# Moving the first Strassen-Winograd weight sum of each gate/up pair from VectorE to accumulating GpSimd DMAs, with the other weight sums reordered

A Trainium2 kernel in raw Bass, reviewed for correctness before it was run.

## The reference

~~~python
import math
import jax, jax.numpy as jnp
from jax import lax
import numpy as np
D_MODEL = 1024
BATCH = 1
SEQ = 512
DEPTH = 1
DEC_BATCH = 8
DEC_SEQ = 4
PAST_LEN = 2048
PAGE_SIZE = 128
N_HEADS = 8
N_KV_HEADS = 2
HEAD_DIM = 64
GQA_GROUP = N_HEADS // N_KV_HEADS
D_ATTN = N_HEADS * HEAD_DIM
D_CONV = D_MODEL - D_ATTN
D_MIX = D_ATTN + D_CONV
D_KV = N_KV_HEADS * HEAD_DIM
D_IN = D_ATTN + 2 * D_KV + 3 * D_CONV
CONV_WIDTH = 3
WINDOW = 128
BLOCK = 128
N_META = 16
N_BUCKETS = 32
MAX_DISTANCE = 128
D_FF = 2816
DN_ALPHA = (2 * DEPTH) ** 0.25
DN_BETA = (8 * DEPTH) ** -0.25
LN_EPS = 1e-5
kernel_name = "hymba_swa_shortconv_macaron_deepnorm_step"
def layer_norm(x, g, b):
    xf = x.astype(jnp.float32)
    mu = jnp.mean(xf, axis=-1, keepdims=True)
    var = jnp.mean(jnp.square(xf - mu), axis=-1, keepdims=True)
    y = (xf - mu) * lax.rsqrt(var + LN_EPS) * g.astype(jnp.float32) + b.astype(jnp.float32)
    return y.astype(x.dtype)
def swiglu(x, wg, wu, wd):
    return (jax.nn.silu(x @ wg) * (x @ wu)) @ wd
def t5_bucket(d):
    d = jnp.maximum(d, 0)
    max_exact = N_BUCKETS // 2
    df = jnp.maximum(d, 1).astype(jnp.float32)
    large = max_exact + (jnp.log(df / max_exact) / math.log(MAX_DISTANCE / max_exact)
                         * (N_BUCKETS - max_exact)).astype(jnp.int32)
    large = jnp.minimum(large, N_BUCKETS - 1)
    return jnp.where(d < max_exact, d, large)
def rel_bias_heads(d, rel_tab):
    b = rel_tab[t5_bucket(d)].astype(jnp.float32)
    b = jnp.moveaxis(b, -1, 0)
    return b.reshape((N_KV_HEADS, GQA_GROUP) + d.shape)
def sink_softmax(s, sink):
    sk = sink.astype(jnp.float32).reshape(N_KV_HEADS, GQA_GROUP, 1, 1)
    m = jnp.maximum(jnp.max(s, axis=-1, keepdims=True), sk)
    p = jnp.exp(s - m)
    return p / (jnp.sum(p, axis=-1, keepdims=True) + jnp.exp(sk - m))
def project(x, w):
    z = x @ w
    cuts = [D_ATTN, D_ATTN + D_KV, D_ATTN + 2 * D_KV,
            D_ATTN + 2 * D_KV + D_CONV, D_ATTN + 2 * D_KV + 2 * D_CONV]
    q, k, v, bg, cg, h = jnp.split(z, cuts, axis=-1)
    lead = x.shape[:-1]
    q = q.reshape(lead + (N_HEADS, HEAD_DIM))
    k = k.reshape(lead + (N_KV_HEADS, HEAD_DIM))
    v = v.reshape(lead + (N_KV_HEADS, HEAD_DIM))
    return q, k, v, bg, cg, h
def swa_prompt(q, k, v, sink, rel_tab):
    B, L = q.shape[0], q.shape[1]
    pad = (-L) % BLOCK
    nb = (L + pad) // BLOCK
    padf = lambda t: jnp.pad(t, ((0, 0), (pad, 0), (0, 0), (0, 0)))
    qb = padf(q).reshape(B, nb, BLOCK, N_KV_HEADS, GQA_GROUP, HEAD_DIM)
    kb = padf(k).reshape(B, nb, BLOCK, N_KV_HEADS, HEAD_DIM)
    vb = padf(v).reshape(B, nb, BLOCK, N_KV_HEADS, HEAD_DIM)
    def band(t):
        prev = jnp.pad(t, ((0, 0), (1, 0), (0, 0), (0, 0), (0, 0)))[:, :nb]
        return jnp.concatenate([prev, t], axis=2)
    kk, vv = band(kb), band(vb)
    s = jnp.einsum('bnqkgd,bnskd->bnkgqs', qb, kk).astype(jnp.float32) * (HEAD_DIM ** -0.5)
    qi = jnp.arange(BLOCK)
    sj = jnp.arange(2 * BLOCK)
    d = qi[:, None] + BLOCK - sj[None, :]
    key_idx = (jnp.arange(nb)[:, None] - 1) * BLOCK + sj[None, :]
    valid = ((d >= 0) & (d <= WINDOW))[None] & (key_idx >= pad)[:, None, :]
    s = jnp.where(valid[None, :, None, None], s + rel_bias_heads(d, rel_tab), -jnp.inf)
    p = sink_softmax(s, sink).astype(vv.dtype)
    o = jnp.einsum('bnkgqs,bnskd->bnqkgd', p, vv).reshape(B, nb * BLOCK, D_ATTN)[:, pad:]
    return o, k[:, -WINDOW:], v[:, -WINDOW:]
def swa_sample(q, k, v, k_buf, v_buf, sink, rel_tab):
    B, T = q.shape[0], q.shape[1]
    W = k_buf.shape[1]
    kk = jnp.concatenate([k_buf.astype(k.dtype), k], axis=1)
    vv = jnp.concatenate([v_buf.astype(v.dtype), v], axis=1)
    qg = q.reshape(B, T, N_KV_HEADS, GQA_GROUP, HEAD_DIM)
    s = jnp.einsum('btkgd,bskd->bkgts', qg, kk).astype(jnp.float32) * (HEAD_DIM ** -0.5)
    d = jnp.arange(T)[:, None] + W - jnp.arange(W + T)[None, :]
    valid = (d >= 0) & (d <= WINDOW)
    s = jnp.where(valid, s + rel_bias_heads(d, rel_tab), -jnp.inf)
    p = sink_softmax(s, sink).astype(vv.dtype)
    o = jnp.einsum('bkgts,bskd->btkgd', p, vv).reshape(B, T, D_ATTN)
    return o, kk[:, -WINDOW:], vv[:, -WINDOW:]
def short_conv(u, prev, w):
    T = u.shape[1]
    full = jnp.concatenate([prev.astype(u.dtype), u], axis=1)
    out = sum(w[j] * full[:, j:j + T] for j in range(CONV_WIDTH))
    return out, full[:, -(CONV_WIDTH - 1):]
def token_mixer(x, attend, conv_prev, w_in_l, conv_w_l, w_out_l):
    q, k, v, bg, cg, h = project(x, w_in_l)
    a, k_state, v_state = attend(q, k, v)
    c, conv_state = short_conv(cg * h, conv_prev, conv_w_l)
    y = jnp.concatenate([a, bg * c], axis=-1) @ w_out_l
    return y, k_state, v_state, conv_state
def trunk_layer(x, attend, conv_prev, w_in_l, conv_w_l, w_out_l, wg_l, wu_l, wd_l, g_l, b_l):
    x = layer_norm(DN_ALPHA * x + 0.5 * swiglu(x, wg_l[0], wu_l[0], wd_l[0]), g_l[0], b_l[0])
    y, ks, vs, cs = token_mixer(x, attend, conv_prev, w_in_l, conv_w_l, w_out_l)
    x = layer_norm(DN_ALPHA * x + y, g_l[1], b_l[1])
    x = layer_norm(DN_ALPHA * x + 0.5 * swiglu(x, wg_l[1], wu_l[1], wd_l[1]), g_l[2], b_l[2])
    return x, ks, vs, cs
def setup_inputs(seed: int = 0) -> dict:
    key = jax.random.key(seed)
    ks = jax.random.split(key, 16)
    nrm = lambda k, shape: jax.random.normal(k, shape, jnp.float32)
    x_prompt = nrm(ks[0], (BATCH, SEQ, D_MODEL))
    x_sample = nrm(ks[1], (DEC_BATCH, DEC_SEQ, D_MODEL))
    cache_k = nrm(ks[2], (DEPTH, DEC_BATCH, WINDOW, N_KV_HEADS, HEAD_DIM))
    cache_v = nrm(ks[3], (DEPTH, DEC_BATCH, WINDOW, N_KV_HEADS, HEAD_DIM)) * DN_BETA
    state_conv = nrm(ks[4], (DEPTH, DEC_BATCH, CONV_WIDTH - 1, D_CONV)) * DN_BETA
    meta_tokens = nrm(ks[5], (N_META, D_MODEL))
    rel_bias = 0.5 * nrm(ks[6], (N_BUCKETS, N_HEADS))
    col_scale = jnp.concatenate([
        jnp.ones((D_ATTN + D_KV,), jnp.float32),
        jnp.full((D_KV,), DN_BETA, jnp.float32),
        jnp.ones((2 * D_CONV,), jnp.float32),
        jnp.full((D_CONV,), DN_BETA, jnp.float32)])
    w_in = nrm(ks[7], (DEPTH, D_MODEL, D_IN)) * (D_MODEL ** -0.5) * col_scale
    conv_w = nrm(ks[8], (DEPTH, CONV_WIDTH, D_CONV)) * (CONV_WIDTH ** -0.5)
    attn_sink = nrm(ks[9], (DEPTH, N_HEADS))
    w_out = nrm(ks[10], (DEPTH, D_MIX, D_MODEL)) * (D_MIX ** -0.5) * DN_BETA
    ffn_w_gate = nrm(ks[11], (DEPTH, 2, D_MODEL, D_FF)) * (D_MODEL ** -0.5)
    ffn_w_up = nrm(ks[12], (DEPTH, 2, D_MODEL, D_FF)) * (D_MODEL ** -0.5) * DN_BETA
    ffn_w_down = nrm(ks[13], (DEPTH, 2, D_FF, D_MODEL)) * (D_FF ** -0.5) * DN_BETA
    ln_g = 1.0 + 0.02 * nrm(ks[14], (DEPTH, 3, D_MODEL))
    ln_b = 0.02 * nrm(ks[15], (DEPTH, 3, D_MODEL))
    return {"x_prompt": x_prompt, "x_sample": x_sample, "cache_k": cache_k,
            "cache_v": cache_v, "state_conv": state_conv, "meta_tokens": meta_tokens,
            "rel_bias": rel_bias, "w_in": w_in, "conv_w": conv_w, "attn_sink": attn_sink,
            "w_out": w_out, "ffn_w_gate": ffn_w_gate, "ffn_w_up": ffn_w_up,
            "ffn_w_down": ffn_w_down, "ln_g": ln_g, "ln_b": ln_b}
def reference(x_prompt, x_sample, cache_k, cache_v, state_conv, meta_tokens, rel_bias,
              w_in, conv_w, attn_sink, w_out, ffn_w_gate, ffn_w_up, ffn_w_down, ln_g, ln_b):
    Bp = x_prompt.shape[0]
    meta = jnp.broadcast_to(meta_tokens.astype(x_prompt.dtype)[None], (Bp, N_META, D_MODEL))
    xp = jnp.concatenate([meta, x_prompt], axis=1)
    xs = x_sample
    conv_zero = jnp.zeros((Bp, CONV_WIDTH - 1, D_CONV), xp.dtype)
    kp_l, vp_l, cp_l, ks_l, vs_l, cs_l = [], [], [], [], [], []
    for l in range(DEPTH):
        def attend_p(q, k, v, l=l):
            return swa_prompt(q, k, v, attn_sink[l], rel_bias)
        def attend_s(q, k, v, l=l):
            return swa_sample(q, k, v, cache_k[l], cache_v[l], attn_sink[l], rel_bias)
        xp, kp, vp, cp = trunk_layer(xp, attend_p, conv_zero, w_in[l], conv_w[l], w_out[l],
                                     ffn_w_gate[l], ffn_w_up[l], ffn_w_down[l], ln_g[l], ln_b[l])
        xs, kss, vss, css = trunk_layer(xs, attend_s, state_conv[l], w_in[l], conv_w[l], w_out[l],
                                        ffn_w_gate[l], ffn_w_up[l], ffn_w_down[l], ln_g[l], ln_b[l])
        kp_l.append(kp); vp_l.append(vp); cp_l.append(cp)
        ks_l.append(kss); vs_l.append(vss); cs_l.append(css)
    y_prompt = xp[:, N_META:]
    y_sample = xs
    new_k_prompt = jnp.stack(kp_l, axis=0)
    new_v_prompt = jnp.stack(vp_l, axis=0)
    new_conv_prompt = jnp.stack(cp_l, axis=0)
    new_k_sample = jnp.stack(ks_l, axis=0)
    new_v_sample = jnp.stack(vs_l, axis=0)
    new_conv_sample = jnp.stack(cs_l, axis=0)
    return (y_prompt, y_sample, new_k_prompt, new_v_prompt, new_conv_prompt,
            new_k_sample, new_v_sample, new_conv_sample)
_drawn_inputs = setup_inputs
def setup_inputs(seed=0):
    import zlib
    import numpy as np
    out = dict(_drawn_inputs(seed))
    spreads = {}
    factors = {'meta_tokens': 3.589, 'rel_bias': 3.87, 'attn_sink': 8.0}
    for name, (base, spread) in spreads.items():
        noise = np.random.default_rng([zlib.crc32(name.encode()), seed]).standard_normal(out[name].shape)
        drawn = base * np.exp(spread * noise) if base else spread * noise
        out[name] = __import__('jax').numpy.asarray(drawn.astype(out[name].dtype))
    for name, factor in factors.items():
        out[name] = (out[name] * factor).astype(out[name].dtype)
    return out
~~~

## The kernel before

This version passed the check below.

Parts that the change does not touch are left out, as marked.

~~~python
from contextlib import ExitStack
import numpy as np
import concourse.bass as bass
from concourse import mybir
from concourse.alu_op_type import AluOpType as ALU
ACT = mybir.ActivationFunctionType
F32 = mybir.dt.float32
F32R = mybir.dt.float32r
AX_X = mybir.AxisListType.X
P = 128
D_MODEL = 1024
SEQ = 512
N_META = 16
DEC_BATCH = 8
DEC_SEQ = 4
N_HEADS = 8
N_KV = 2
GQA = N_HEADS // N_KV
HEAD_DIM = 64
D_ATTN = N_HEADS * HEAD_DIM
D_CONV = D_MODEL - D_ATTN
D_KV = N_KV * HEAD_DIM
WINDOW = 128
N_BUCKETS = 32
MAX_DISTANCE = 128
D_FF = 2816
ALPHA = float(2.0 ** 0.25)
LN_EPS = 1e-5
SCALE = HEAD_DIM ** -0.5
MASKED = -1.0e30
PROMPT = N_META + SEQ
SAMPLE = DEC_BATCH * DEC_SEQ
TOK = PROMPT + SAMPLE
HALF = TOK // 2
KT = D_MODEL // P
FT = D_FF // P
CT = D_CONV // P
XT = 112
N_XT = TOK // XT
LAST_KEYS = PROMPT - WINDOW
QT = KT // 2
SLOTS = 4
RING = 6
RAWS = 8
N_PAIRS = FT // 2 - 1
A_PAIRS = 4
A_TILES = 2 + 2 * A_PAIRS
H_TILES = FT - A_TILES
K_UNITS = (((0, 4), (4, 8), (8, A_TILES)), ((0, 4), (4, 8), (8, H_TILES)))
KU = len(K_UNITS[0])
C_PAIRS = KT // 2
WI_ORDER = (("k", 0), ("v", 0), ("q", 0), ("q", 1), ("q", 2), ("q", 3),
            ("cg", 0), ("h", 0), ("cg", 1), ("h", 1), ("bg", 0), ("bg", 1),
            ("cg", 2), ("h", 2), ("cg", 3), ("h", 3), ("bg", 2), ("bg", 3))
WI_GROUPS = (4, 2, 4, 4, 4)
# ... lines 56 to 68 left out
UNITS = plan_units()
U_GU = (UNITS.index(("gu", 0, 0)), UNITS.index(("gu", 1, 0)))
U_WI = UNITS.index(("wi", 0))
U_WO = UNITS.index(("wo", 0))
U_END = len(UNITS)
U_ENDS = (U_WI, U_END)
def pair_unit(f, j):
    return UNITS.index(("st", f, j, 0))
def down_units(f, chunk):
# ... lines 78 to 80 left out
BLOCKS = ((0, 96), (96, 96), (192, 88), (280, 124), (404, 124))
ITEMS = [(b, g) for b in range(len(BLOCKS)) for g in range(N_KV)] + [("s", 0), ("s", 1)]
ITEMS_H0 = 6
QMAX = 124
SPAN = QMAX + WINDOW
S_COLS = WINDOW + SAMPLE
T_W = WINDOW - 1 + SPAN + 1
# ... lines 88 to 94 left out
WI_STEPS = wi_steps()
Y_TILES = [(0, 16, 96), (0, 112, 112), (0, 224, 56), (1, 280, 56), (1, 336, 112), (1, 448, 112)]
X_DMAS = [2, 1, 1, 1, 2]
X_PARTS = ((0, 1, 2), (3, 4))
N_CONSTS = 2 + 1 + 3 + 1 + 4
V_TILES = ([(0, "v", 0, 96), (1, "v", 0, 96), (2, "v", 96, 96), (3, "v", 64, 128), (4, "v", 192, 88)],
# ... lines 101 to 103 left out
PREP = 2 * WI_GROUPS[0] - 1
Z_KV = (1, WI_GROUPS[0] + 1)
CONV_ORDER = [(WI_ORDER[u][1], half) for u, half in WI_STEPS if WI_ORDER[u][0] == "h"]
BG_ORDER = [(WI_ORDER[u][1], half) for u, half in WI_STEPS if WI_ORDER[u][0] == "bg"]
# ... lines 108 to 146 left out
FREE, DONE, T_WI = plan_steps()
T_WO = T_WI + 2 * len(WI_ORDER)
T_GU = (0, T_WO + 2 * KT)
# ... lines 150 to 162 left out
SLOT, BEFORE = plan_slots()
# ... lines 164 to 191 left out
LOADS, RAW, LOAD_BEFORE, ARRIVED = plan_loads()
def raw_read(key):
    n, b = key
    return n + {"": 0, "11": 4, "12": 5, "21": 3, "22": 6}[b] + 1
# ... lines 196 to 209 left out
RESIDUALS = plan_residuals()
def r_at(*key):
    return R_FREE + RESIDUALS.index(key) + 1
def r_count(L, c):
# ... lines 214 to 218 left out
R_FREE = 4
# ... lines 220 to 230 left out
def build(nc, x_prompt, x_sample, cache_k, cache_v, state_conv, meta_tokens, rel_bias, w_in, conv_w,
# ... lines 232 to 235 left out
    with ctx:
        def sb(name, shape, dt=F32, stack=ctx):
            return stack.enter_context(nc.sbuf_tensor(name, shape, dt))
        def sem(name):
            return ctx.enter_context(nc.semaphore(name))
# ... lines 241 to 329 left out
        banks = ctx.enter_context(nc.psum_tensor("banks", [P, 8, 512], F32))
        acc = [banks[:, i, :] for i in range(4)]
        aux = [banks[:, 4 + i, :] for i in range(4)]
        bias_dram = nc.dram_tensor("bias_dram", (N_HEADS, QMAX, T_W), F32, kind="Internal").ap()
        weights_in = [sem(f"weights_in{i}") for i in range(RAWS)]
        x_in = [sem(f"x_in{i}") for i in range(N_XT)]
        consts_in = sem("consts_in")
# ... lines 337 to 340 left out
        vc_in = sem("vc_in")
        outputs_out = sem("outputs_out")
        hi_ready = sem("hi_ready")
        lo_ready = sem("lo_ready")
        lo_pool = sem("lo_pool")
        steps_done = sem("steps_done")
        memset_done = sem("memset_done")
        params_t = sem("params_t")
        coef_ready = sem("coef_ready")
        table_ready = sem("table_ready")
        xt_done = sem("xt_done")
        ident_in = sem("ident_in")
        x0_dve = sem("x0_dve")
        x0_act = sem("x0_act")
        combined = sem("combined")
        combo_hi = sem("combo_hi")
        combo_ready = sem("combo_ready")
        blocks_summed = sem("blocks_summed")
        p1_copied = sem("p1_copied")
        u2_copied = sem("u2_copied")
        p5_copied = sem("p5_copied")
        c11_done = sem("c11_done")
        c12_done = sem("c12_done")
        c22_done = sem("c22_done")
        silu_h0 = sem("silu_h0")
        silu_h1 = sem("silu_h1")
        h0_done = sem("h0_done")
        h1_done = sem("h1_done")
        h0_hi_done = sem("h0_hi_done")
        h1_hi_done = sem("h1_hi_done")
        h0_ready = sem("h0_ready")
        h1_ready = sem("h1_ready")
        x_hi_done = sem("x_hi_done")
        x_ready = sem("x_ready")
        res_biased = sem("res_biased")
        silu_done = sem("silu_done")
        h_done = sem("h_done")
# ... lines 378 to 440 left out
        G0, B0, C0 = 0, 24, 48
        def raw(key, k):
            r = RAW[key]
            return (w_raw[:, r, :] if r < SLOTS else more_raw[:, r - SLOTS, :]).rearrange("p (k n) -> p k n", k=k)
# ... lines 445 to 472 left out
        AB = 2 * (WI_GROUPS[0] + WI_GROUPS[1])
# ... lines 474 to 480 left out
        MIXER_OUTS = 2 + 2 + 2 * DEC_BATCH + 3
        WO_STEPS = 2 * KT
# ... lines 483 to 486 left out
        LN_PIECES = {3: range(0, 2), 4: range(2, 4), 5: range(4, 8)}
        WO_PIECES = {10: range(0, 2), 11: range(2, 4), 12: range(4, 6), 13: range(6, 8)}
        POOL_LO = tuple(range(4))
        POOL_TILES = 3
# ... lines 491 to 494 left out
        STAT_PARTS = ((0, 4), (4, 7), (7, 8))
        def rows_count(t, part):
            return 3 * t + part + 1 if t < 3 else 9 + 3 * part + t - 3 + 1
        def y_units(half, pool):
            return [(3 * half + t, b) for t in range(3) for b in range(2) if (t < 2 and b == 0) == pool]
        def x_bank(part, c):
# ... lines 501 to 523 left out
        def _(sp):
            def raw_free(key):
                before = LOAD_BEFORE[key]
                if before is not None:
# ... lines 528 to 530 left out
            def gate_up(f, u):
                key = (U_GU[f] + u, "")
                w = (w_gate, w_up)[u % 2][0, f].rearrange("(k p) n -> p k n", p=P)
                raw_free(key)
                sp.dma_start(raw(key, KT), w[:, :, (u // 2) * P:(u // 2 + 1) * P]).then_inc(weights_in[RAW[key]], 16)
            def pair(f, j):
                for b in ("11", "12", "21", "22"):
# ... lines 538 to 540 left out
                    raw_free(key)
                    sp.dma_start(raw(key, QT), w[:, k0:k0 + QT, n0:n0 + 2 * P]).then_inc(weights_in[RAW[key]], 16)
            def down(n):
                _, f, chunk, cp, ku, _ = UNITS[n]
# ... lines 545 to 547 left out
                sp.dma_start(raw((n, ""), QT)[:, 0:k1 - k0, :],
                             w[:, k0:k1, 2 * P * cp:2 * P * (cp + 1)]).then_inc(weights_in[RAW[n, ""]], 16)
            def load_constants():
                for dst, src in ((hot, one_hot), (bias_row, mask_row), (rel_tab, rel_bias),
# ... lines 552 to 597 left out
            for n, (kind, c) in enumerate(WI_ORDER):
# ... lines 599 to 601 left out
                if kind == "q":
                    for g in range(N_KV):
                        at = (GQA * g + c) * HEAD_DIM
                        sp.dma_start(raw((n, ""), KT)[:, :, g * HEAD_DIM:(g + 1) * HEAD_DIM],
                                     w_in_k[:, :, at:at + HEAD_DIM]).then_inc(weights_in[r], 16)
                else:
                    at = COL0[kind] + c * P
                    sp.dma_start(raw((n, ""), KT), w_in_k[:, :, at:at + P]).then_inc(weights_in[r], 16)
                if n == U_WI + 7:
                    sp.wait_ge(steps_done, T_WI)
# ... lines 612 to 634 left out
            for n in range(U_WO, U_GU[1]):
# ... lines 636 to 638 left out
                for g in range(N_KV):
                    src = w_out[0][g * GQA * HEAD_DIM:(g + 1) * GQA * HEAD_DIM, c * P:(c + 1) * P]
                    sp.dma_start(raw((n, ""), KT)[g * HEAD_DIM:(g + 1) * HEAD_DIM, 0:GQA, :],
                                 src.rearrange("(k p) n -> p k n", p=HEAD_DIM)).then_inc(weights_in[r], 16)
                sp.dma_start(raw((n, ""), KT)[:, GQA:KT, :],
                             w_out[0][D_ATTN:, c * P:(c + 1) * P].rearrange("(k p) n -> p k n", p=P)
                             ).then_inc(weights_in[r], 16)
            n_out = MIXER_OUTS
            sp.wait_ge(vt_copied, 2)
# ... lines 648 to 676 left out
        def _(pe):
# ... lines 678 to 859 left out
            def down_both(f, chunk, cp):
                n0 = UNITS.index(("dn", f, chunk, cp, 0, None))
                q = N_PAIRS * f + (N_PAIRS if chunk else A_PAIRS)
                for ku in range(KU):
                    pe.wait_ge(lo_ready, n0 + ku + 1)
                    if cp == 0:
                        hidden_made(f, chunk, ku)
# ... lines 867 to 880 left out
            def down_half(f, cp, half):
                n0 = UNITS.index(("dn", f, 1, cp, 0, half))
                for c in range(2):
# ... lines 884 to 887 left out
                    else:
                        pe.wait_ge(h0_done, N_PAIRS * (f + 1) - 1)
                    for ku in range(KU):
                        pe.wait_ge(lo_ready, n0 + ku + 1)
                        mm = down_part(n0 + ku, c, half)
                        if c == 1 or ku == KU - 1:
# ... lines 894 to 1098 left out
                    tr.then_inc(ut_done, 1)
            feed_forward(1)
            transpose_rows(1, range(KT - 1, KT))
        @block.scalar
        def _(act):
            def weight_hi(n):
                k = tiles_of(n) * P
                act.wait_ge(weights_in[RAW[n, ""]], ARRIVED[n, ""])
                if BEFORE[n] is not None:
                    act.wait_ge(steps_done, FREE[BEFORE[n]])
                nc.scalar.activation(split_hi(n, 1)[:, 0, 0:k], raw((n, ""), 1)[:, 0, 0:k], ACT.Copy).then_inc(hi_ready, 1)
            def block_hi(f, j, s):
                n0 = pair_unit(f, j)
                n = n0 + s
                src = split_sum(n) if s == 2 else raw((n0, ("11", "12", None, "21", "11", "12", "22")[s]), 1)
                if s in (0, 1, 6):
                    key = (n0, ("11", "12", "22")[s // 1 if s < 2 else 2])
                    act.wait_ge(weights_in[RAW[key]], ARRIVED[key])
                else:
                    act.wait_ge(blocks_summed, 4 * (N_PAIRS * f + j) + ({4: 1, 2: 2, 5: 3, 3: 4} if j == 0 else {4: 1, 3: 2, 2: 3, 5: 4})[s])
                if BEFORE[n] is not None:
                    act.wait_ge(steps_done, FREE[BEFORE[n]])
                nc.scalar.activation(split_hi(n, 1), src, ACT.Copy).then_inc(hi_ready, 1)
            def next_hi(n):
                if n is None:
                    return
                if UNITS[n][0] == "st":
                    block_hi(*UNITS[n][1:])
                else:
                    weight_hi(n)
            def silu(f, half, ab, first=False):
                m = 4 * f + 2 * half + ab
                act.wait_ge(steps_done, DONE["gu", f, 2 * ab, half])
                if m >= 2 or not first:
                    act.wait_ge(h_done, m - 1)
                nc.scalar.activation(silu_g[:, ab, 0:width(half, f)], acc[2 * ab][:, 0:width(half, f)], ACT.Silu).then_inc(silu_done, 1)
            def hidden_hi(f, half, ab):
                m = 4 * f + 2 * half + ab
                act.wait_ge(h_done, m + 1)
                nc.scalar.activation(h_hi[:, ab, cols(half, f)], h_f32[:, ab, 0:width(half, f)], ACT.Copy).then_inc(h_hi_done, 1)
            def combination_hi(f, i):
# ... lines 1140 to 1142 left out
                else:
                    act.wait_ge(steps_done, FREE[U_GU[f] + 3])
                    dst = x_hi[:, 0:QT, HALF:TOK]
                nc.scalar.activation(dst, t_raw[:, i, :, :], ACT.Copy).then_inc(combo_hi, 1)
            def gate_up_first(f, ahead=0):
                n = U_GU[f] + 4
                if ahead < 1:
                    silu(f, 0, 0, first=f == 0)
# ... lines 1151 to 1161 left out
                else:
                    bias_residual(3, range(0, QT))
                    silu(f, 1, 0)
                    bias_residual(3, range(QT, KT))
                    next_hi(n + 2)
                    combination_hi(f, 1)
# ... lines 1168 to 1459 left out
            rows_std(3)
            rows_std(4)
            rows_norm(*y_units(1, True)[0])
            rows_std(5)
            rows_norm(*y_units(1, True)[1])
        @block.vector
        def _(dve):
            def weight_lo(n):
                k = tiles_of(n) * P
                if n in POOL_LO:
                    k -= POOL_TILES * P
                dve.wait_ge(hi_ready, n + 1)
                nc.vector.tensor_tensor(split_lo(n, 1)[:, 0, 0:k], raw((n, ""), 1)[:, 0, 0:k],
                                        split_hi(n, 1)[:, 0, 0:k].bitcast(F32), ALU.subtract).then_inc(lo_ready, 1)
            def block_sum(f, j, i):
                n0, q = pair_unit(f, j), N_PAIRS * f + j
                a11, a12, a21, a22 = [raw((n0, b), 1) for b in ("11", "12", "21", "22")]
                s2 = split_sum(n0 + 2)
                if i == 0:
                    dve.wait_ge(weights_in[RAW[n0, "21"]], ARRIVED[n0, "21"])
                    out, a, b, op = a11, a11, a21, ALU.subtract
                elif i == 1:
                    dve.wait_ge(weights_in[RAW[n0, "22"]], ARRIVED[n0, "22"])
                    out, a, b, op = a21, a21, a22, ALU.add
                elif i == 2:
                    dve.wait_ge(blocks_summed, 4 * q + 1)
                    dve.wait_ge(weights_in[RAW[n0, "22"]], ARRIVED[n0, "22"])
                    if BEFORE[n0 + 2] is not None:
                        dve.wait_ge(steps_done, FREE[BEFORE[n0 + 2]])
                    out, a, b, op = s2, a22, a11, ALU.subtract
                else:
                    dve.wait_ge(blocks_summed, 4 * q + (2 if j == 0 else 3))
                    out, a, b, op = a12, a12, s2, ALU.subtract
                nc.vector.tensor_tensor(out, a, b, op).then_inc(blocks_summed, 1)
            def block_lo(f, j, s):
                n0 = pair_unit(f, j)
                n = n0 + s
                src = split_sum(n) if s == 2 else raw((n0, ("11", "12", None, "21", "11", "12", "22")[s]), 1)
                dve.wait_ge(hi_ready, n + 1)
                nc.vector.tensor_tensor(split_lo(n, 1), src, split_hi(n, 1).bitcast(F32), ALU.subtract).then_inc(lo_ready, 1)
            def next_lo(n):
                if n is None:
                    return
                if UNITS[n][0] != "st":
                    weight_lo(n)
                    return
                _, f, j, s = UNITS[n]
                if s == 2 and j:
                    block_sum(f, j, 2)
                    block_sum(f, j, 3)
                block_lo(f, j, s)
                if s == 1 and j:
                    block_sum(f, j, 0)
                    block_sum(f, j, 1)
            def hidden(f, half, ab, first=False):
                m = 4 * f + 2 * half + ab
                dve.wait_ge(silu_done, m + 1)
                dve.wait_ge(steps_done, DONE["gu", f, 2 * ab + 1, half])
                if m >= 2 or not first:
                    dve.wait_ge(h_hi_done, m - 1)
                    dve.wait_ge(h_ready, m - 1)
                w = width(half, f)
                nc.vector.scalar_tensor_tensor(h_f32[:, ab, 0:w], silu_g[:, ab, 0:w], 0.5, acc[2 * ab + 1][:, 0:w],
                                               ALU.mult, ALU.mult).then_inc(h_done, 1)
            def hidden_lo(f, half, ab):
                m = 4 * f + 2 * half + ab
                dve.wait_ge(h_hi_done, m + 1)
                nc.vector.tensor_tensor(h_lo[:, ab, cols(half, f)], h_f32[:, ab, 0:width(half, f)],
                                        h_hi[:, ab, cols(half, f)].bitcast(F32), ALU.subtract).then_inc(h_ready, 1)
            def combination(f, i):
                b11, b12 = x_res[:, 0:QT, 0:HALF], x_res[:, 0:QT, HALF:TOK]
                b21, b22 = x_res[:, QT:KT, 0:HALF], x_res[:, QT:KT, HALF:TOK]
                if f and i < 2:
                    dve.wait_ge(res_biased, 3 * KT + (QT if i == 0 else KT))
                if i in (1, 3):
                    dve.wait_ge(combined, 4 * f + (1 if i == 1 else 2))
                a, b = ((b12, b11), (b22, t_raw[:, 0, :, :]), (b22, b12), (b21, t_raw[:, 1, :, :]))[i]
                nc.vector.tensor_tensor(t_raw[:, i, :, :], a, b, ALU.subtract).then_inc(combined, 1)
            def combination_lo(f, i):
                dve.wait_ge(combo_hi, 4 * f + (1, 0, 2, 3)[i] + 1)
                lo, hi = ((t_lo[:, i, :, :], t_hi[:, i, :, :]) if i < 3 else
                          (x_lo[:, 0:QT, HALF:TOK], x_hi[:, 0:QT, HALF:TOK]))
                nc.vector.tensor_tensor(lo, t_raw[:, i, :, :], hi.bitcast(F32), ALU.subtract).then_inc(combo_ready, 1)
            def gate_up_first(f, ahead=0):
                n = U_GU[f] + 4
                if ahead < 1:
                    hidden(f, 0, 0, first=f == 0)
                hidden_lo(f, 0, 0)
                if ahead < 2:
                    hidden(f, 0, 1, first=f == 0)
                hidden_lo(f, 0, 1)
                if f == 0:
                    next_lo(n)
                    next_lo(n + 1)
                    block_sum(f, 0, 0)
                    combination(f, 0)
                    combination(f, 1)
                    combination_lo(f, 1)
                    block_sum(f, 0, 2)
                    hidden(f, 1, 0)
                    block_sum(f, 0, 3)
                else:
                    block_sum(f, 0, 2)
                    combination(f, 0)
                    hidden(f, 1, 0)
                    combination(f, 1)
                    next_lo(n + 1)
                    combination_lo(f, 1)
                    block_sum(f, 0, 3)
                next_lo(n + 2)
                combination_lo(f, 0)
                block_sum(f, 0, 1)
                hidden(f, 1, 1)
                next_lo(n + 3)
                if f == 0:
                    parameters()
                hidden_lo(f, 1, 0)
                combination(f, 2)
                combination_lo(f, 2)
                next_lo(n + 4)
                combination(f, 3)
                next_lo(n + 5)
                hidden_lo(f, 1, 1)
                combination_lo(f, 3)
            def pair_step(f, j, s):
                n, q, off = pair_unit(f, j) + s, N_PAIRS * f + j, N_META * f
                x, y, z = pair_banks(j)
                h0, tiles = h0_sb[q % 2], pair_tiles(j)
                if s == 1:
                    dve.wait_ge(steps_done, FREE[n])
                    dve.wait_ge(p1_copied, q + 1)
                    nc.vector.tensor_tensor(h0[:, :, off:HALF], h0[:, :, off:HALF], z[:, :, off:HALF], ALU.add
                                            ).then_inc(c11_done, 1)
                elif s == 4:
                    dve.wait_ge(steps_done, FREE[n])
                    dve.wait_ge(p5_copied, q + 1)
                    nc.vector.tensor_tensor(c22_sb[:, :, :], c22_sb[:, :, :], x, ALU.add).then_inc(c22_done, 1)
                elif s == 5:
                    dve.wait_ge(steps_done, FREE[n])
                    dve.wait_ge(u2_copied, q + 1)
                    nc.vector.tensor_tensor(h1_sb[:, :, :], h1_sb[:, :, :], y, ALU.add).then_inc(c12_done, 1)
                elif s == 6:
                    dve.wait_ge(steps_done, FREE[n])
                    dve.wait_ge(silu_h0, q + 1)
                    nc.vector.scalar_tensor_tensor(h0[:, :, off:HALF], h0[:, :, off:HALF], 0.5, x[:, :, off:HALF],
                                                   ALU.mult, ALU.mult).then_inc(h0_done, 1)
                next_lo(following(n))
                if s == 5:
                    dve.wait_ge(silu_h1, q + 1)
# ... lines 1609 to 1611 left out
                elif s == 6:
                    dve.wait_ge(h1_hi_done, q + 1)
                    nc.vector.tensor_tensor(h_lo[:, tiles, HALF:TOK], h1_sb[:, :, :],
                                            h_hi[:, tiles, HALF:TOK].bitcast(F32), ALU.subtract).then_inc(h1_ready, 1)
                    dve.wait_ge(h0_hi_done, q + 1)
                    nc.vector.tensor_tensor(h_lo[:, tiles, off:HALF], h0[:, :, off:HALF],
                                            h_hi[:, tiles, off:HALF].bitcast(F32), ALU.subtract).then_inc(h0_ready, 1)
            def residual_first(f, c, half):
                dve.wait_ge(steps_done, DONE[f, 0, c, half])
                x = x_res[:, c, cols(half, f)]
                nc.vector.scalar_tensor_tensor(x, x, ALPHA, banks[:, down_bank(0, c, half), 0:width(half, f)],
                                               ALU.mult, ALU.add).then_inc(r_done, 1)
            def residual(L, c, bank, step, first=False, last=False):
                half = L % 2
# ... lines 1626 to 1629 left out
                if L in (2, 3):
                    nc.vector.scalar_tensor_tensor(x, x, ALPHA, a, ALU.mult, ALU.add).then_inc(r_done, 1)
                else:
                    dve.wait_ge(r_done, r_at(L // 4, 0, c, half))
                    nc.vector.tensor_tensor(x, x, a, ALU.add).then_inc(r_done, 1)
                if last or L >= 3 or first:
                    return
                dve.wait_ge(r_done, r_count(L, c))
                if c == 1:
                    if L >= 2:
                        dve.wait_ge(var_done, L - 1)
                    nc.vector.tensor_tensor(s, x_res[:, bass.ds(0, 1), ln_cols(L)], x, ALU.add).then_inc(sum_done, 2)
                else:
                    dve.wait_ge(sum_done, sum_count(L, c - 1))
                    nc.vector.tensor_tensor(s, s, x, ALU.add).then_inc(sum_done, 1)
            def ln_center(L, chunks=range(KT)):
                dve.wait_ge(mean_done, L + 1)
                for c in chunks:
                    x = x_res[:, c, ln_cols(L)]
                    nc.vector.tensor_tensor(x, x, mean_bank(L)[:, 0:ln_width(L)], ALU.subtract).then_inc(centered, 1)
            def ln_sum_squares(L):
                s = squares_of(L, 4)
                for c in range(5, KT):
                    dve.wait_ge(squared, KT * L + c + 1)
                    if c >= 6:
                        dve.wait_ge(sq_dve, 3 * L + c - 5)
                    nc.vector.tensor_tensor(s, s, squares_of(L, c), ALU.add).then_inc(sq_dve, 1)
            def ln_rstd(L):
                dve.wait_ge(std_done, L + 1)
# ... lines 1659 to 1666 left out
            def ln_lo(L, chunks):
                for c in chunks:
                    b = B0 + 8 * (L // 2) + c
                    dve.wait_ge(x_hi_done, KT * (2 + L) + c + 1)
                    nc.vector.scalar_tensor_tensor(x_lo[:, c, ln_cols(L)], x_res[:, c, ln_cols(L)],
                                                   coef[:, b:b + 1], x_hi[:, c, ln_cols(L)].bitcast(F32),
                                                   ALU.add, ALU.subtract).then_inc(x_ready, 1)
            def ln_apply(L, chunks):
                for c in chunks:
# ... lines 1676 to 1697 left out
            def rows_gain(half, i):
# ... lines 1699 to 1702 left out
                nc.vector.scalar_tensor_tensor(y_rows[0:w, t, feats], y_bank(t, b)[0:w, :], row_mv[0:w, t, 0:1],
                                               g_row[0:w, feats], ALU.subtract, ALU.mult).then_inc(rows_gained, 1)
            def rows_out(half, i):
                units = y_units(half, False)
# ... lines 1707 to 1710 left out
                nc.vector.scalar_tensor_tensor(y_rows[0:w, t, feats], y_rows[0:w, t, feats], row_rstd[0:w, t:t + 1],
                                               b_row[0:w, feats], ALU.mult, ALU.add).then_inc(y_dve, 1)
            def down_first(f):
                if f:
# ... lines 1715 to 1722 left out
            def down(f):
                for i, n in enumerate(down_units(f, 1)):
# ... lines 1725 to 1741 left out
                    if f == 0 and e in LN_PIECES:
                        ln_apply(0, LN_PIECES[e][:2])
                    next_lo(following(n))
                    if f == 0 and e == 5:
                        ln_apply(0, LN_PIECES[e][2:])
# ... lines 1747 to 1757 left out
                            rows_out(0, 2 * e - 12)
                            rows_out(0, 2 * e - 11)
                        if e == 7:
                            for part in range(2):
                                for t in range(3, 6):
                                    rows_stats(t, part)
            def parameters():
                dve.wait_ge(params_t, 1)
                nc.vector.tensor_copy(coef[:, 0:60], aux[0][:, 0:60]).then_inc(coef_ready, 1)
                dve.wait_ge(params_t, 2)
                nc.vector.tensor_tensor(bias_row[:, :], bias_row[:, :], aux[1][0:N_HEADS, 0:T_W], ALU.add
                                        ).then_inc(table_ready, 1)
            def feed_forward(f):
                if f == 1:
                    dve.wait_ge(outputs_out, 16 * MIXER_OUTS)
                    next_lo(U_GU[1] + 4)
                    ln_center(3)
                    ln_sum_squares(3)
                    block_sum(f, 0, 0)
                    ln_rstd(3)
                    hidden(f, 0, 0)
                    ln_apply(3, range(0, 4))
                    hidden(f, 0, 1)
                    ln_apply(3, range(4, KT))
                gate_up_first(f, ahead=f + 1)
                for j in range(A_PAIRS):
                    for s in range(7):
                        pair_step(f, j, s)
                down_first(f)
                for j in range(A_PAIRS, N_PAIRS):
                    for s in range(7):
                        pair_step(f, j, s)
                down(f)
            nc.vector.memset(mean_of[:, :], 1.0 / D_MODEL).then_inc(memset_done, 1)
            nc.vector.memset(eps[:, :], LN_EPS).then_inc(memset_done, 1)
            nc.vector.memset(warm[:, 0:1], 0.0).then_inc(r_done, R_FREE)
            def token_copy(part, c):
# ... lines 1795 to 1797 left out
            def token_lo(part, c):
                cs = x_cols(part)
                dve.wait_ge(x_hi_done, KT * part + c + 1)
                nc.vector.tensor_tensor(x_lo[:, c, cs], x_res[:, c, cs], x_hi[:, c, cs].bitcast(F32), ALU.subtract
                                        ).then_inc(x_ready, 1)
            for c in (0, 2, 4):
# ... lines 1804 to 1846 left out
            def gate(m):
# ... lines 1848 to 1859 left out
                nc.vector.tensor_tensor(mix_lo[:, 4 + c, cols(half, 1)], h_f32[:, e % 2, 0:w],
                                        mix_hi[:, 4 + c, cols(half, 1)].bitcast(F32), ALU.subtract).then_inc(gated_lo, 1)
            def mask_and_max(a):
                b, g = ITEMS[a]
# ... lines 1864 to 1871 left out
                if b == "s":
                    if g == 0:
                        dve.wait_ge(bias_s_in, 16 * 16)
                    nc.vector.scalar_tensor_tensor(probs[:, a % 3, 0, 0:span], aux[0][:, 0:span], SCALE,
                                                   bias_s[:, g, :], ALU.mult, ALU.add).then_inc(masked, 1)
                    sk = sink_row[:, :]
                else:
# ... lines 1879 to 1894 left out
            def denominators(a):
                rows, heads, span = item_shape(a)
                dve.wait_ge(exps_done, a + 1)
                den, rd = row_sum[0:rows, a % 3, 0:heads], r_den[0:rows, a % 3, 0:heads]
                nc.vector.tensor_tensor(den, den, sink_exp[0:rows, a % 3, 0:heads], ALU.add).then_inc(den_done, 1)
                dve.wait_ge(den_done, a + 1)
                nc.vector.reciprocal(rd, den).then_inc(rden_done, 1)
# ... lines 1902 to 1996 left out
            rows_out(1, 3)
        @block.gpsimd
        def _(pool):
            def weight_lo(n):
                pool.wait_ge(hi_ready, n + 1)
                k = (KT - POOL_TILES) * P
                nc.gpsimd.tensor_tensor(split_lo(n, 1)[:, 0, k:], raw((n, ""), 1)[:, 0, k:],
                                        split_hi(n, 1)[:, 0, k:].bitcast(F32), ALU.subtract).then_inc(lo_pool, 1)
            def ln_sum_squares(L):
                s = ln_sum[:, L % 2, 0:ln_width(L)]
                for c in range(1, 4):
                    pool.wait_ge(squared, KT * L + c + 1)
                    if c >= 2:
                        pool.wait_ge(sq_pool, 3 * L + c - 1)
                    nc.gpsimd.tensor_tensor(s, squares_of(L, 0) if c == 1 else s, squares_of(L, c), ALU.add
                                            ).then_inc(sq_pool, 1)
            def convolve(e):
                c, half = CONV_ORDER[e]
                pool.wait_ge(z_dve, step_count("h", c, half))
                if e >= 1:
                    pool.wait_ge(taps_added, 2 * e)
                if c >= 2:
                    pool.wait_ge(z_dve, step_count("bg", c - 2, half))
                n = HALF if half == 0 else PROMPT - HALF
                for j in range(3):
                    w = C0 + CT * j + c
                    at = half * HALF + j
                    last = nc.gpsimd.tensor_scalar(taps[:, j, 0:n], u_p[:, c, at:at + n], coef[:, w:w + 1], None, ALU.mult)
                    if half:
                        last = nc.gpsimd.tensor_scalar(
                            taps[:, j, n:HALF].rearrange("p (b t) -> p b t", b=DEC_BATCH),
                            u_s[:, c, :, j:j + DEC_SEQ], coef[:, w:w + 1], None, ALU.mult)
                last.then_inc(taps_done, 1)
                pool.wait_ge(taps_done, e + 1)
                nc.gpsimd.tensor_tensor(taps[:, 0, :], taps[:, 0, :], taps[:, 1, :], ALU.add).then_inc(taps_added, 1)
                pool.wait_ge(taps_added, 2 * e + 1)
                nc.gpsimd.tensor_tensor(conv[:, half, c % 2, :], taps[:, 0, :], taps[:, 2, :], ALU.add
                                        ).then_inc(taps_added, 1)
            for n in range(4):
                weight_lo(n)
            for L in range(2):
                ln_sum_squares(L)
            for m in range(AB, len(WI_STEPS)):
                u, half = WI_STEPS[m]
                if WI_ORDER[u][0] == "h":
                    if m == WI_STEPS.index((WI_ORDER.index(("h", 0)), 0)):
                        pool.wait_ge(zero_done, 2)
                        pool.wait_ge(kct_copied, 1)
                    convolve(CONV_ORDER.index((WI_ORDER[u][1], half)))
            for k in range(WO_STEPS):
                if k == 8:
                    ln_sum_squares(2)
            ln_sum_squares(3)
            pool.wait_ge(norm_rows_in, 32)
            for half in range(2):
                for i, (t, b) in enumerate(y_units(half, True)):
                    w, feats = Y_TILES[t][2], slice(512 * b, 512 * b + 512)
                    y = y_rows[0:w, t, feats]
                    pool.wait_ge(rows_normed, 2 * half + i + 1)
                    nc.gpsimd.tensor_tensor(y, y, g_row[0:w, feats], ALU.mult).then_inc(rows_pool, 1)
                    pool.wait_ge(rows_pool, 2 * half + i + 1)
                    nc.gpsimd.tensor_tensor(y, y, b_row[0:w, feats], ALU.add).then_inc(y_pool, 1)
_INS = ["x_prompt", "x_sample", "cache_k", "cache_v", "state_conv", "meta_tokens", "rel_bias", "w_in", "conv_w",
        "attn_sink", "w_out", "ffn_w_gate", "ffn_w_up", "ffn_w_down", "ln_g", "ln_b"]
_OUTS = [(1, SEQ, D_MODEL), (DEC_BATCH, DEC_SEQ, D_MODEL), (1, 1, WINDOW, N_KV, HEAD_DIM),
         (1, 1, WINDOW, N_KV, HEAD_DIM), (1, 1, 2, D_CONV), (1, DEC_BATCH, WINDOW, N_KV, HEAD_DIM),
         (1, DEC_BATCH, WINDOW, N_KV, HEAD_DIM), (1, DEC_BATCH, 2, D_CONV)]
def kernel(**inputs):
    import concourse.bacc as bacc
    from concourse.bass_utils import run_bass_kernel_spmd
    nc = bacc.Bacc("TRN2", target_bir_lowering=False, num_devices=1, dynamic_dma_scratch_size=1024)
    one_hot, mask = bias_constants()
    arrays = {name: np.ascontiguousarray(inputs[name]) for name in _INS}
    arrays |= {"identity": np.eye(P, dtype=np.float32), "one_hot": one_hot, "mask_row": mask}
    args = [nc.dram_tensor(f"in_{n}", a.shape, mybir.dt.from_np(a.dtype), kind="ExternalInput").ap()
            for n, a in arrays.items()]
    args += [nc.dram_tensor(f"out_{i}", s, F32, kind="ExternalOutput").ap() for i, s in enumerate(_OUTS)]
# ... lines 2074 to 2077 left out
~~~

## The change

The change takes S1 = A21 + A22 off VectorE. GpSimd issues DMAs that read the second half of the up weights again from DRAM and add them onto the loaded "21" block, so VectorE makes three sums per pair instead of four. S2 becomes S1 − A11, S3 is recovered as A22 − S2 in the "11" buffer, and S4 stays A12 − S2. A new semaphore, `s1_summed`, tells ScalarE and VectorE when the "21" block holds S1.

~~~diff
--- before.py
+++ after.py
@@ -355,8 +355,9 @@
         combined = sem("combined")
         combo_hi = sem("combo_hi")
         combo_ready = sem("combo_ready")
         blocks_summed = sem("blocks_summed")
+        s1_summed = sem("s1_summed")
         p1_copied = sem("p1_copied")
         u2_copied = sem("u2_copied")
         p5_copied = sem("p5_copied")
         c11_done = sem("c11_done")
@@ -1113,10 +1114,12 @@
                 src = split_sum(n) if s == 2 else raw((n0, ("11", "12", None, "21", "11", "12", "22")[s]), 1)
                 if s in (0, 1, 6):
                     key = (n0, ("11", "12", "22")[s // 1 if s < 2 else 2])
                     act.wait_ge(weights_in[RAW[key]], ARRIVED[key])
-                else:
-                    act.wait_ge(blocks_summed, 4 * (N_PAIRS * f + j) + ({4: 1, 2: 2, 5: 3, 3: 4} if j == 0 else {4: 1, 3: 2, 2: 3, 5: 4})[s])
+                elif s == 3:
+                    act.wait_ge(s1_summed, 32 * (N_PAIRS * f + j + 1))
+                else:
+                    act.wait_ge(blocks_summed, 3 * (N_PAIRS * f + j) + {2: 1, 4: 2, 5: 3}[s])
                 if BEFORE[n] is not None:
                     act.wait_ge(steps_done, FREE[BEFORE[n]])
                 nc.scalar.activation(split_hi(n, 1), src, ACT.Copy).then_inc(hi_ready, 1)
             def next_hi(n):
@@ -1474,22 +1477,19 @@
             def block_sum(f, j, i):
                 n0, q = pair_unit(f, j), N_PAIRS * f + j
                 a11, a12, a21, a22 = [raw((n0, b), 1) for b in ("11", "12", "21", "22")]
                 s2 = split_sum(n0 + 2)
-                if i == 0:
-                    dve.wait_ge(weights_in[RAW[n0, "21"]], ARRIVED[n0, "21"])
-                    out, a, b, op = a11, a11, a21, ALU.subtract
-                elif i == 1:
-                    dve.wait_ge(weights_in[RAW[n0, "22"]], ARRIVED[n0, "22"])
-                    out, a, b, op = a21, a21, a22, ALU.add
-                elif i == 2:
-                    dve.wait_ge(blocks_summed, 4 * q + 1)
-                    dve.wait_ge(weights_in[RAW[n0, "22"]], ARRIVED[n0, "22"])
+                if i == 2:
+                    dve.wait_ge(s1_summed, 32 * (q + 1))
                     if BEFORE[n0 + 2] is not None:
                         dve.wait_ge(steps_done, FREE[BEFORE[n0 + 2]])
-                    out, a, b, op = s2, a22, a11, ALU.subtract
-                else:
-                    dve.wait_ge(blocks_summed, 4 * q + (2 if j == 0 else 3))
+                    out, a, b, op = s2, a21, a11, ALU.subtract
+                elif i == 0:
+                    dve.wait_ge(blocks_summed, 3 * q + 1)
+                    dve.wait_ge(weights_in[RAW[n0, "22"]], ARRIVED[n0, "22"])
+                    out, a, b, op = a11, a22, s2, ALU.subtract
+                else:
+                    dve.wait_ge(blocks_summed, 3 * q + 1)
                     out, a, b, op = a12, a12, s2, ALU.subtract
                 nc.vector.tensor_tensor(out, a, b, op).then_inc(blocks_summed, 1)
             def block_lo(f, j, s):
                 n0 = pair_unit(f, j)
@@ -1505,13 +1505,11 @@
                     return
                 _, f, j, s = UNITS[n]
                 if s == 2 and j:
                     block_sum(f, j, 2)
+                    block_sum(f, j, 0)
                     block_sum(f, j, 3)
                 block_lo(f, j, s)
-                if s == 1 and j:
-                    block_sum(f, j, 0)
-                    block_sum(f, j, 1)
             def hidden(f, half, ab, first=False):
                 m = 4 * f + 2 * half + ab
                 dve.wait_ge(silu_done, m + 1)
                 dve.wait_ge(steps_done, DONE["gu", f, 2 * ab + 1, half])
@@ -1550,26 +1548,25 @@
                 hidden_lo(f, 0, 1)
                 if f == 0:
                     next_lo(n)
                     next_lo(n + 1)
-                    block_sum(f, 0, 0)
                     combination(f, 0)
                     combination(f, 1)
                     combination_lo(f, 1)
                     block_sum(f, 0, 2)
                     hidden(f, 1, 0)
+                    block_sum(f, 0, 0)
                     block_sum(f, 0, 3)
                 else:
                     block_sum(f, 0, 2)
                     combination(f, 0)
                     hidden(f, 1, 0)
                     combination(f, 1)
-                    next_lo(n + 1)
+                    block_sum(f, 0, 0)
                     combination_lo(f, 1)
                     block_sum(f, 0, 3)
                 next_lo(n + 2)
                 combination_lo(f, 0)
-                block_sum(f, 0, 1)
                 hidden(f, 1, 1)
                 next_lo(n + 3)
                 if f == 0:
                     parameters()
@@ -1772,9 +1769,9 @@
                     dve.wait_ge(outputs_out, 16 * MIXER_OUTS)
                     next_lo(U_GU[1] + 4)
                     ln_center(3)
                     ln_sum_squares(3)
-                    block_sum(f, 0, 0)
+                    next_lo(U_GU[1] + 5)
                     ln_rstd(3)
                     hidden(f, 0, 0)
                     ln_apply(3, range(0, 4))
                     hidden(f, 0, 1)
@@ -2031,10 +2028,19 @@
                 nc.gpsimd.tensor_tensor(taps[:, 0, :], taps[:, 0, :], taps[:, 1, :], ALU.add).then_inc(taps_added, 1)
                 pool.wait_ge(taps_added, 2 * e + 1)
                 nc.gpsimd.tensor_tensor(conv[:, half, c % 2, :], taps[:, 0, :], taps[:, 2, :], ALU.add
                                         ).then_inc(taps_added, 1)
+            def second_row_sum(f, j):
+                key = (pair_unit(f, j), "21")
+                pool.wait_ge(weights_in[RAW[key]], ARRIVED[key])
+                w = w_up[0, f].rearrange("(k p) n -> p k n", p=P)
+                for k in range(0, QT, 2):
+                    nc.gpsimd.dma_start(raw(key, QT)[:, k:k + 2, :], w[:, QT + k:QT + k + 2, (2 + 2 * j) * P:(4 + 2 * j) * P],
+                                        accum_op=ALU.add).then_inc(s1_summed, 16)
             for n in range(4):
                 weight_lo(n)
+            for j in range(N_PAIRS):
+                second_row_sum(0, j)
             for L in range(2):
                 ln_sum_squares(L)
             for m in range(AB, len(WI_STEPS)):
                 u, half = WI_STEPS[m]
@@ -2045,9 +2051,12 @@
                     convolve(CONV_ORDER.index((WI_ORDER[u][1], half)))
             for k in range(WO_STEPS):
                 if k == 8:
                     ln_sum_squares(2)
+            second_row_sum(1, 0)
             ln_sum_squares(3)
+            for j in range(1, N_PAIRS):
+                second_row_sum(1, j)
             pool.wait_ge(norm_rows_in, 32)
             for half in range(2):
                 for i, (t, b) in enumerate(y_units(half, True)):
                     w, feats = Y_TILES[t][2], slice(512 * b, 512 * b + 512)
~~~

## The check

The check is the build for the chip, then a run in the instruction-level simulator with its race detector on. The run must end, and the outputs must be finite and agree with the reference within bounds. The ways it can end:

A. it passes
B. a data race: two accesses to the same memory (SBUF, PSUM or DRAM) that nothing orders, a PSUM bank conflict among them
C. a semaphore race: a wait that different increments can meet, or an increment or clear that is not ordered with a wait and can change what the wait sees
D. deadlock or hang: instructions wait on each other for ever, whether the build finds the cycle, the simulator stops, or the run times out
E. NaN or inf turns up in an output or on the way
F. wrong values: finite, but they differ from the reference by more than the check allows
G. a read of memory that was never written or still holds another tile's data, or an access out of bounds
H. the build refuses the kernel: no space, an operand or instruction that the hardware rules do not allow, or a check of the builder such as low-precision accumulation
I. the chip stops the program with an error

## The review, before the run

**`s1_summed` (least trusted).** `second_row_sum` issues two DMAs per pair (`range(0, QT, 2)` with QT = 4), each with `.then_inc(s1_summed, 16)`. That is 32 per pair, so the final totals match the waits `32 * (q + 1)`.

The doubt is which increments make up each intermediate value. All 20 pairs share this one semaphore. Between the pairs of the first feed-forward GpSimd's code waits only on `weights_in[RAW[key]]` for the next "21" load, never on `s1_summed`.

Eight raw buffers hold two pairs of four blocks.
- At the start, pair 1 can take the buffers of the four `gu` units. Those are free once their splits have been made.
- Later, by this count, pair j+1 refills buffers that pair j−1 released by its s = 3 to 6 splits. All of those come before VectorE's `dve.wait_ge(s1_summed, 32 * (q + 1))` for pair j.
- `plan_loads` is not shown, so this rests on the buffer count.

Take pair 0 with DMAs a and b, and pair 1 with DMAs c and d. Nothing orders the issue of c after the wait for 32. The value 32 can be a + b, or a + c with b still writing k-tiles 2 and 3 of "21". Partial engine completions mix in the same way.

The Trainium skill's DMA page says that DMAs of one queue are not ordered in completion, and that each in-flight slot needs its own semaphore. The kernel's weight and token loads obey this with `weights_in{i}` per raw buffer and `x_in{i}` per tile. No line closes the doubt here. Both readers are exposed: `block_sum` with i = 2, and `block_hi` with s = 3.

**Raw "21" otherwise.** The accumulate starts after the load has arrived. The buffer's reload waits for the s = 3 lo, which follows both reads of S1. This is sound if the S1 wait is sound.

**`blocks_summed`.** Every path now runs i = 2, 0, 3, which gives 3q+1, 3q+2 and 3q+3. The ScalarE map `{2: 1, 4: 2, 5: 3}` agrees for j = 0 in both feed-forwards and for j > 0. Safe.

**In-place "11" and "12".** "11" is overwritten after the s = 0 lo and after S2 has completed (`3 * q + 1`). "12" is overwritten after the s = 1 lo. "22" is waited for before S3 is made. s2 is read by S3 and S4 before `block_lo(f, j, 2)`. Safe.

**Algebra and shapes.** A22 − (A21 + A22 − A11) = A11 − A21, with only extra fp32 rounding. The source `w[:, QT + k:QT + k + 2, (2 + 2 * j) * P:(4 + 2 * j) * P]` is [128, 2, 256], and so is the destination. The B blocks split K by rows, so A22 is the up matrix's second K half. All operands are fp32 with no cast.

**Deadlock.**
- In the first feed-forward GpSimd waits through ten pairs before `ln_sum_squares(0)`, which is needed only after them.
- In the second, pair 0's "21" was already waited for by VectorE before `ln_rstd(3)`, so putting it before GpSimd's `ln_sum_squares(3)` adds no visible cycle.
- `next_lo(U_GU[1] + 5)` now comes before `ln_rstd(3)`. It needs ScalarE to make that hi before it waits on that LN's results. In the shown `else` branch of ScalarE's `gate_up_first` the first `next_hi` call is `next_hi(n + 2)`, and a six-deep ring lets +5 be prefetched. The exact place is not shown, so some risk remains.
- lo order stays +4, +5, +6, with no duplicate.

**Build.** Accumulation is issued from GpSimd, as the skill requires. `dynamic_dma_scratch_size=1024` is small, but each DMA has 256 runs of 1 KiB, about 17 descriptors per engine on the write side. The split in two looks made for this limit.

**Uninitialised data and NaN.** The accumulate target is fully loaded first. No new division or exponential is added.

Chances: A 18, B 9, C 55, D 9, E 0, F 2, G 1, H 5, I 1.

Forecast: C

## The result

The version failed with a semaphore race.

~~~text
SemaphoreRace: DVE (I-10697) waits for semaphore $136 s1_summed >= 32, which can be met by Pool (I-12710) (incremented it to 16), Pool (I-12711) (incremented it to 32) and also by Pool (I-12710) (incremented it to 16), Pool (I-12711) (incremented it to 32), Pool (I-12714) (incremented it to 64): on hardware the wait may pass after either.
~~~

## The repair

A later version passed the same check. Against the failing version:

~~~diff
--- before.py
+++ after.py
@@ -350,19 +350,19 @@
         table_ready = sem("table_ready")
         xt_done = sem("xt_done")
         ident_in = sem("ident_in")
         x0_dve = sem("x0_dve")
         x0_act = sem("x0_act")
         combined = sem("combined")
         combo_hi = sem("combo_hi")
         combo_ready = sem("combo_ready")
         blocks_summed = sem("blocks_summed")
-        s1_summed = sem("s1_summed")
+        s1_summed = [sem(f"s1_summed{i}") for i in range(2)]
         p1_copied = sem("p1_copied")
         u2_copied = sem("u2_copied")
         p5_copied = sem("p5_copied")
         c11_done = sem("c11_done")
         c12_done = sem("c12_done")
         c22_done = sem("c22_done")
         silu_h0 = sem("silu_h0")
         silu_h1 = sem("silu_h1")
         h0_done = sem("h0_done")
@@ -1110,19 +1110,19 @@
                 nc.scalar.activation(split_hi(n, 1)[:, 0, 0:k], raw((n, ""), 1)[:, 0, 0:k], ACT.Copy).then_inc(hi_ready, 1)
             def block_hi(f, j, s):
                 n0 = pair_unit(f, j)
                 n = n0 + s
                 src = split_sum(n) if s == 2 else raw((n0, ("11", "12", None, "21", "11", "12", "22")[s]), 1)
                 if s in (0, 1, 6):
                     key = (n0, ("11", "12", "22")[s // 1 if s < 2 else 2])
                     act.wait_ge(weights_in[RAW[key]], ARRIVED[key])
                 elif s == 3:
-                    act.wait_ge(s1_summed, 32 * (N_PAIRS * f + j + 1))
+                    act.wait_ge(s1_summed[j % 2], 32 * ((N_PAIRS * f + j) // 2 + 1))
                 else:
                     act.wait_ge(blocks_summed, 3 * (N_PAIRS * f + j) + {2: 1, 4: 2, 5: 3}[s])
                 if BEFORE[n] is not None:
                     act.wait_ge(steps_done, FREE[BEFORE[n]])
                 nc.scalar.activation(split_hi(n, 1), src, ACT.Copy).then_inc(hi_ready, 1)
             def next_hi(n):
                 if n is None:
                     return
                 if UNITS[n][0] == "st":
@@ -1473,19 +1473,19 @@
                     k -= POOL_TILES * P
                 dve.wait_ge(hi_ready, n + 1)
                 nc.vector.tensor_tensor(split_lo(n, 1)[:, 0, 0:k], raw((n, ""), 1)[:, 0, 0:k],
                                         split_hi(n, 1)[:, 0, 0:k].bitcast(F32), ALU.subtract).then_inc(lo_ready, 1)
             def block_sum(f, j, i):
                 n0, q = pair_unit(f, j), N_PAIRS * f + j
                 a11, a12, a21, a22 = [raw((n0, b), 1) for b in ("11", "12", "21", "22")]
                 s2 = split_sum(n0 + 2)
                 if i == 2:
-                    dve.wait_ge(s1_summed, 32 * (q + 1))
+                    dve.wait_ge(s1_summed[j % 2], 32 * (q // 2 + 1))
                     if BEFORE[n0 + 2] is not None:
                         dve.wait_ge(steps_done, FREE[BEFORE[n0 + 2]])
                     out, a, b, op = s2, a21, a11, ALU.subtract
                 elif i == 0:
                     dve.wait_ge(blocks_summed, 3 * q + 1)
                     dve.wait_ge(weights_in[RAW[n0, "22"]], ARRIVED[n0, "22"])
                     out, a, b, op = a11, a22, s2, ALU.subtract
                 else:
                     dve.wait_ge(blocks_summed, 3 * q + 1)
@@ -2029,19 +2029,19 @@
                 pool.wait_ge(taps_added, 2 * e + 1)
                 nc.gpsimd.tensor_tensor(conv[:, half, c % 2, :], taps[:, 0, :], taps[:, 2, :], ALU.add
                                         ).then_inc(taps_added, 1)
             def second_row_sum(f, j):
                 key = (pair_unit(f, j), "21")
                 pool.wait_ge(weights_in[RAW[key]], ARRIVED[key])
                 w = w_up[0, f].rearrange("(k p) n -> p k n", p=P)
                 for k in range(0, QT, 2):
                     nc.gpsimd.dma_start(raw(key, QT)[:, k:k + 2, :], w[:, QT + k:QT + k + 2, (2 + 2 * j) * P:(4 + 2 * j) * P],
-                                        accum_op=ALU.add).then_inc(s1_summed, 16)
+                                        accum_op=ALU.add).then_inc(s1_summed[j % 2], 16)
             for n in range(4):
                 weight_lo(n)
             for j in range(N_PAIRS):
                 second_row_sum(0, j)
             for L in range(2):
                 ln_sum_squares(L)
             for m in range(AB, len(WI_STEPS)):
                 u, half = WI_STEPS[m]
                 if WI_ORDER[u][0] == "h":
~~~

## Why

The fault that the checker reports is that twenty pairs share one counting semaphore, with no order that it finds between the wait for one pair and the increments of the next. `N_PAIRS = FT // 2 - 1` is 10, and there are two feed-forwards. `second_row_sum` issues two DMAs per pair, each ending in `.then_inc(s1_summed, 16)`, so a pair adds 32. The readers wait for the running total: VectorE with `dve.wait_ge(s1_summed, 32 * (q + 1))`, ScalarE with `act.wait_ge(s1_summed, 32 * (N_PAIRS * f + j + 1))`. The totals are right. What is missing is any order between the wait for one pair and the increments of the next.

Inside `second_row_sum`, GpSimd's code waits only on `pool.wait_ge(weights_in[RAW[key]], ARRIVED[key])`, which says that this pair's "21" block has been loaded. It says nothing about the earlier pair's accumulation having landed or having been waited for. There are eight raw buffers (`RAWS = 8`) and four blocks per pair, so pair 1's "21" can be loaded while pair 0's is still in use.

The threshold in the message is 32. On VectorE that is only q = 0, the `block_sum(f, 0, 2)` of the first feed-forward. The increments to 16 and to 32 are the first two, which are pair 0's. The increment to 64 is the fourth, so I-12714 belongs to pair 1. The checker finds that this increment is not ordered after the wait for 32. The wait can therefore be met by a set of increments that includes a DMA for another block.

In the repair, `s1_summed` becomes two semaphores. The increment goes to `s1_summed[j % 2]`, and the two waits become `32 * (q // 2 + 1)` and `32 * ((N_PAIRS * f + j) // 2 + 1)`. Adjacent pairs no longer share a semaphore. Because `N_PAIRS` is even, `j % 2` is also the parity of q, so `q // 2 + 1` counts the pairs of that parity so far, across both feed-forwards.

Within one semaphore, the next increments come from pair q + 2. Its DMAs wait for its own "21" load. With eight buffers, that load appears to need one that pair q gives up at its s = 3 or later. ScalarE's wait for S1 comes before its s = 3 split, and VectorE's comes before S2 is made, so both waits have passed by then. If that holds, then when a wait for pair q is open, only pair q's two DMAs can supply the missing 32, and it needs both in full.

This is a cure and not a silencing. The wait now implies that both halves of "21" have landed. All four places in the repair belong to it: the declaration, the two waits and the increment. The reordered sums, the new `blocks_summed` counts and the place of `second_row_sum` in GpSimd's program stay as they were, and the repaired version passed with them.

Some points are not settled. `plan_loads` is not printed, so the q + 2 ordering rests on the buffer count and on the repaired version passing. The message names only VectorE's wait; ScalarE's has the same form, but no run above shows the checker objecting to it. The message also does not say why it lists the increment to 64 and not the one between 32 and 64.

## On a chip

The Trainium skill's DMA page says that two in-flight DMAs sharing a semaphore can let a wait pass before the earlier one has landed, because the later one's early engine completions fill the count, and reports stale reads seen that way. If that happened here, VectorE or ScalarE would read parts of "21" that hold A21 without A22 added, and S2 with the sums made from it, or the hi/lo split of S1, could be silently wrong. How often the timing would allow it is not run.

## The review in hindsight

The review named the fault and its letter. The deciding step was to ask "which increments make up each intermediate value" after finding the totals right, and then to look for what holds back GpSimd's next DMAs. It found only `weights_in[RAW[key]]` and concluded "Nothing orders the issue of c after the wait for 32", and the message reports the same missing order for pair 1's second DMA, which is issued after c. Setting eight raw buffers against four blocks per pair showed that two pairs can overlap; the same count suggests why two semaphores were enough here.

Its example, a + c with b still writing, is not the set that the tool printed, which has the first two increments together with the fourth. The missing order is the same. The claim that pair j+1 can refill buffers before the wait for pair j was reasoned without `plan_loads`, and the result is consistent with it. Its checks of `blocks_summed`, the in-place sums, the shapes and deadlock are supported by the repaired version, which passed without changing those lines.

## What to carry to other kernels

When work moves from an in-order compute engine to DMAs, correct totals on a counting semaphore are not enough. For each wait, list every increment that can be issued before that wait has passed; if one belongs to a later transfer whose issuer has not waited for the earlier one to land, and the wait is for less than the total of them all, the wait does not prove the earlier one has landed. Give each transfer that can be in flight, or each group of transfers whose full total is waited for, its own semaphore, for example by alternating as many semaphores as there are buffer generations in flight, and check that reuse of a semaphore is ordered after all waits on its previous value.
